# A change to a kernel

A Trainium2 kernel in raw Bass. Each change is traced through the code before it is run; then its result is given, and at the end why.

## The inputs

From the reference program:

~~~python
D_MODEL = 1024
BATCH = 1
SEQ = 512
DEPTH = 2
N_MIXERS = 2
N_A_LAYERS = (DEPTH + 1) // 2
N_B_LAYERS = DEPTH // 2
EPS = 1e-6
HG_HEADS = 6
HG_KDIM = 128
HG_VDIM = 128
HG_CHUNK = 64
HG_F = HG_HEADS * HG_KDIM
HG_V = HG_HEADS * HG_VDIM
MLA_HEADS = 6
MLA_Q_LORA = 384
MLA_KV_LORA = 256
MLA_NOPE = 128
MLA_ROPE = 64
MLA_QK = MLA_NOPE + MLA_ROPE
MLA_VDIM = 128
ROPE_THETA = 10000.0
Q_BLOCK = 128
MEM_LEN = 256
MEM_HEADS = 4
MEM_HDIM = 64
MEM_W = MEM_HEADS * MEM_HDIM
MIX_W = 768
OUT_W = MIX_W + MEM_W
HG_IN_W = 2 * HG_F + 2 * HG_V + MEM_W
MLA_IN_W = MLA_Q_LORA + MLA_KV_LORA + MLA_ROPE + MEM_W
D_FF = 2816
CONV_W = 3
DEPTH_2 = 1
CTX_LEN = 256
GRID_W = 64
W_CONV = 512
W_FNO = 512
N_FGROUPS = 4
N_HEADS = 8
HEAD_DIM = 64
W_ATTN = N_HEADS * HEAD_DIM
WIN_H = 8
WIN_W = 16
Q_BLOCK_W = 16
K_BLOCK_W = 2 * WIN_W
N_BRANCH = 3
NEG_INF = -1e30
D_IN = 4 * W_CONV + 2 * W_FNO + 4 * W_ATTN + N_BRANCH * D_MODEL
KV_LO = 4 * W_CONV + 2 * W_FNO + W_ATTN
def setup_inputs(seed=0):
    out = dict(first_inputs(seed))
    for name, value in second_inputs(seed + 1).items():
        if name != "x":
            out[name + "_2"] = value
    return out
def setup_inputs(seed=0):
    import zlib
    import numpy as np
    out = dict(_drawn_inputs(seed))
    spreads = {}
    factors = {'mix_norm_g': 3.416,
     'ffn_norm_g': 2.847,
     'mem_norm_g': 8.0,
     'mem_q_norm_g': 8.0,
     'mem_k_norm_g': 8.0,
     'conv_b': 2.941,
     'hg_lb_logits': 2.729,
     'hg_out_norm_g': 4.768,
     'mla_qa_norm_g': 8.0,
     'mla_kva_norm_g': 8.0,
     'mla_q_norm_g': 8.0,
     'mla_k_norm_g': 8.0,
     'ctx_2': 8.0,
     'c_ctx_2': 3.944,
     'norm_g_2': 5.454,
     'b_ada_2': 8.0,
     'b_in_2': 8.0,
     'b_conv_2': 64.0,
     'rpb_2': 200.0,
     'w_br_c_2': 2.769}
    for name, (base, spread) in spreads.items():
        noise = np.random.default_rng([zlib.crc32(name.encode()), seed]).standard_normal(out[name].shape)
        drawn = base * np.exp(spread * noise) if base else spread * noise
        out[name] = __import__('jax').numpy.asarray(drawn.astype(out[name].dtype))
    for name, factor in factors.items():
        out[name] = (out[name] * factor).astype(out[name].dtype)
    return out
~~~

## The kernel

This version passes the check below. Parts that the changes do not touch are left out, as marked.

~~~python
from contextlib import ExitStack
import numpy as np
import concourse.bass as bass
from concourse import mybir
from concourse.alu_op_type import AluOpType as ALU
F32, F32R, U32, I32 = mybir.dt.float32, mybir.dt.float32r, mybir.dt.uint32, mybir.dt.int32
ACT = mybir.ActivationFunctionType
AX = mybir.AxisListType.X
P, T, D, KC = 128, 512, 1024, 8
NMEM = 256
FF = 2816
FC = FF // P
HH = 6
# ... lines 14 to 70 left out
def build(nc, dr, out):
# ... lines 72 to 106 left out
    hq, hk, hb, hgate = (w(n, k, [P, HH, T]) for n, k in (("hq", 0), ("hk", 12), ("hb", 24), ("hgate", 36)))
    hv = w("hv", 48, [P, 4, HH * P])
    hA = w("hA", 60, [P, HH, T])
# ... lines 110 to 113 left out
    hS = w("hS", 24, [P, 3, HH, P])
# ... lines 115 to 120 left out
    mqn, mqr, mkn, mkr = (w("mqn", 16, [P, HH, T]), w("mqr", 28, [P, 3, T]), w("mkn", 34, [P, HH, T]),
# ... lines 122 to 124 left out
    mv = at("mv", HR, [P, 4, HH * P])
# ... lines 126 to 131 left out
    oh1, ol1 = w("oh1", 16, [P, HH, T], F32R), w("ol1", 34, [P, HH, T], F32R)
# ... lines 133 to 163 left out
    ps = nc.alloc_psum_tensor("ps", [P, 8, T], F32)
# ... lines 165 to 177 left out
    with ExitStack() as ctx:
# ... lines 179 to 191 left out
        yn_ready, hn_sq, hn_mm, hn_rstd, hn_done = (sem(n) for n in ("yn_ready", "hn_sq", "hn_mm", "hn_rstd", "hn_done"))
# ... lines 193 to 196 left out
        st_tr, st_ta, st_td, st_kv, st_s = (sem(n) for n in ("st_tr", "st_ta", "st_td", "st_kv", "st_s"))
# ... lines 198 to 304 left out
        def _(pe):
# ... lines 306 to 520 left out
                            t, u = slice(c * P, c * P + 64), slice(c * P + 64, c * P + P)
                            if k == 0:
                                last = mm(ps[:, h, c * P:(c + 1) * P], hk[:, h, c * P:(c + 1) * P], hq[:, h, c * P:(c + 1) * P],
                                          start=True, stop=True)
                            elif k < 7:
                                mm(ps[0:64, h, t], hk[:, h, t], hq[:, h, t], start=True, stop=True)
                                last = mm(ps[64:128, h, u], hk[:, h, u], hq[:, h, u], start=True, stop=True)
                            else:
                                last = mm(ps[0:64, h, u], hk[:, h, t], hq[:, h, u], start=True, stop=True)
                    last.then_inc(lv_mm, 1)
                s, b = S_Z0B + 3 + k // 2, k % 2
                if b == 0:
                    pe.wait_ge(emptied, s)
                    pe.wait_ge(lo_ready, s + 1)
                last = three(ps[:, 6 + b, :], wv(s % 2, 256, off=b * P), hv_(), 8)
                if b:
                    last.then_inc(used, 1)
            pe.wait_ge(lv_cp, 16)
            for j in range(2):
                hn_sums(H_QM0 + j, [whole("b64")])
            def key_transposes(n):
                pe.wait_ge(lv_k, 13 + n // 3)
                if n >= 2:
                    pe.wait_ge((st_ta, st_td)[n % 2], n // 2)
                for c in range(3):
                    last = nc.tensor.transpose(ps[:, n % 2, c * P:(c + 1) * P], hk[:, n, c * P:(c + 1) * P], cc("ident"))
                last.then_inc(st_tr, 1)
            def key_values(n):
                pe.wait_ge((st_ta, st_td)[n % 2], n // 2 + 1)
                if n >= 2:
                    pe.wait_ge(st_s, n - 1)
                else:
                    pe.wait_ge(emptied, S_O0)
                for c in range(3):
                    last = mm(ps[:, 6 + n % 2, c * P:(c + 1) * P], hkT[:, n, c, :], hv[:, c, n * P:(n + 1) * P],
                              start=True, stop=True)
                last.then_inc(st_kv, 1)
            def head_out(h):
                pe.wait_ge(st_s, h + 1)
                if h >= 2:
                    pe.wait_ge(ho_u, h - 1)
                    pe.wait_ge(ho_sq, h - 1)
                for c in range(4):
                    t = slice(c * P, (c + 1) * P)
                    last = mm(ps[:, 2 + h % 2, t], hv[:, c, h * P:(h + 1) * P], hA[:, h, t], start=True, stop=(c == 0))
                    if c:
                        last = mm(ps[:, 2 + h % 2, t], hS[:, c - 1, h, :], hq[:, h, t], start=False, stop=True)
                last.then_inc(ho_mm, 1)
            def head_sum(h):
                pe.wait_ge(ho_sq, h + 1)
                if h >= 2:
                    pe.wait_ge(y_lo, Y0_ORDER.index(h - 2) + 1)
                else:
                    pe.wait_ge(hn_done, H_QM0 + h + 1)
                mm(ps[:, 4 + h % 2, :], cc("ones"), sqbuf(h), start=True, stop=True).then_inc(ho_sum, 1)
            def mem_scores(n):
                t = slice(n % 4 * P, n % 4 * P + P)
                for e in range(2):
                    r = slice(64 * e, 64 * e + 64)
                    last = mm(ps[:, e, 0:NMEM], qm0[r, n // 4, t], km0[r, n // 4, :], start=True, stop=True)
                last.then_inc(e_sc, 1)
            def mem_transposes(n):
                if n == 0:
                    pe.wait_ge(st_s, HH)
                else:
                    pe.wait_ge(e_pt, n)
                for e in range(2):
                    pe.wait_ge(e_pn, 2 * n + e + 1)
                    for c in range(2):
                        last = nc.tensor.transpose(ps[:, 6, (2 * e + c) * P:(2 * e + c + 1) * P], prm0[n % 2][:, e, c * P:(c + 1) * P], cc("ident"))
                last.then_inc(e_tp, 1)
            def mem_values(n):
                t = slice(n % 4 * P, n % 4 * P + P)
                pe.wait_ge(e_pt, n + 1)
                if n == 4:
                    pe.wait_ge(y_lo, Y0_ORDER.index(6) + 1)
                for c in range(2):
                    for e in range(2):
                        h = 2 * (n // 4) + e
                        last = mm(ps[64 * e:64 * e + 64, 7, t], vm0[:, c, h * 64:(h + 1) * 64], ptm0[:, e, c, :],
# ... lines 601 to 613 stand in the diff
                if n < 6:
                    head_sum(n)
                else:
                    if n == 6:
                        pe.wait_ge(ho_u, 6)
                        pe.wait_ge(ho_sq, 6)
                        pe.wait_ge(lo_ready, S_O0 + 1)
                    out_part(S_O0, 2 * n - 12, 2 * n - 10, Y0_ORDER, y_lo, 0, y0_act)
                if n:
                    mem_transposes(n - 1)
                if n < 7:
                    pe.wait_ge(e_ex, 2 * n + 2)
                    mem_scores(n + 1)
                if n:
                    mem_values(n - 1)
            pe.wait_ge(e_ex, 16)
            out_rest(S_O0, Y0_ORDER, y_lo, 0, y0_act)
            def ffn(S_U, S_D, layer):
                slot_loop(S_U, 22, plain, raw=(2 * layer + 1, 2 * layer + 1, S_U - 1))
                pe.wait_ge(f_lo, 22 * layer + 11)
                with pe.Fori(0, 4) as i:
                    for n in range(2):
                        s = S_D + 2 * n
                        pe.wait_ge(emptied, 4 * i + (s - 2))
                        for hf in range(2):
                            pe.wait_ge(lo_ready, 4 * i + (s + hf + 1))
                            if n == 0 and hf == 1:
                                pe.wait_ge(f_lo, 22 * layer + 22)
                            par = (s + hf) % 2
                            for k in range(11):
                                for m, (a, b) in enumerate(((0, 0), (0, 1), (1, 0))):
                                    last = mm(ps[:, 4 + n, :], (whi, wlo)[a][:, par, k * P:(k + 1) * P],
                                              (gh, gl)[b][:, 11 * hf + k, :],
                                              start=(hf == 0 and k == 0 and m == 0), stop=(hf == 1 and k == 10 and m == 2))
                            last.then_inc(used, 1)
            ffn(S_U0, S_D0, 0)
            raw_slot(S_Z1, 2, 2, S_Z1 - 2)
            pe.wait_ge(emptied, S_Z1)
            pe.wait_ge(lo_ready, S_Z1 + 2)
            plain((S_Z1 + 1) % 2).then_inc(used, 1)
            for j in range(2):
                hn_sums(H_QM1 + j, [whole("b64")])
            pe.wait_ge(emptied, S_Z1 + 1)
            pe.wait_ge(lo_ready, S_Z1 + 3)
            plain(S_Z1 % 2).then_inc(used, 1)
            s = S_Z1 + 3
            pe.wait_ge(emptied, S_Z1 + 2)
            pe.wait_ge(lo_ready, s + 1)
            for b in range(2):
                last = three(ps[:, 2 * (s % 2) + b, :], wv(s % 2, 256, off=b * P), hv_(), 8)
                if b == 0:
                    hn_sums(H_C1, [whole("ones")] * 3)
            last.then_inc(used, 1)
            def job(pr, k):
                i = place(pr, k)
                bank = FB + i % 2
                s = S_UQ + 2 * pr
                if i < 2:
                    pe.wait_ge(emptied, S_Z1 + 3)
                else:
                    bp, bk = FLAT[i - 2]
                    if bk == 8:
                        pe.wait_ge(m_rs, bp + 1)
                    elif bk in (5, 6):
                        pe.wait_ge(v_ev, 2 * bp + bk - 4)
                    else:
                        pe.wait_ge(m_ev, taken(bp, bk))
                if k < 3:
                    if k == 0:
                        pe.wait_ge(lo_ready, s + 1)
                        pe.wait_ge(nl_lo, 3)
                    last = three(ps[:, bank, :], wv(s % 2, 384, off=k * P), lambda a, c: (lh, ll)[a][:, c, :], 3)
                    if k == 2:
                        last.then_inc(used, 1)
                elif k < 5:
                    if k == 3:
                        pe.wait_ge(lo_ready, s + 2)
                        pe.wait_ge(nl_lo, 5)
                    last = three(ps[:, bank, :], wv((s + 1) % 2, 512, off=(k - 3) * P), lambda a, c: (lh, ll)[a][:, 3 + c, :], 2)
                elif k < 7:
# ... lines 694 to 1035 left out
        def _(act):
# ... lines 1037 to 1092 left out
            act.wait_ge(k_in, 16)
            conv_upto(1)
            rnorm(0, ps[:, 7, :], rstdn[:], 1.0 / D, cc("e1"))
            conv_upto(2)
            for n in range(8):
                act.wait_ge(ev, 8 + n // 2 + 1)
                if n >= 2:
                    act.wait_ge(msq_added, n - 1)
                A(msq[:, n % 2, :], memT[:, n, :], ACT.Square).then_inc(msq_ready, 1)
            load_ada(3)
            load_ada(4)
            conv_upto(3)
            rnorm(1, ps[:, 4, 0:NMEM], msq[:, 2, :], 1.0 / D, cc("e1"))
            load_ada(5)
            load_ada(6)
            conv_upto(4)
            for a in range(7, 10):
                load_ada(a)
            conv_upto(5)
            load_ada(10)
            load_ada(11)
            for l in range(2):
                conv_upto(5 + l)
                for k in range(8):
                    hi(mh[l][:, k, :], wd=NMEM)
            conv_upto(7)
            def hn_sq_(r, tiles):
                for j, (wait, x) in enumerate(tiles):
                    i = HN_AT[r] + j
                    if wait:
                        wait()
                    if i >= 2:
                        act.wait_ge(hn_mm, i - 1)
                    A(sqbuf(i), x, ACT.Square).then_inc(hn_sq, 1)
            def hn_ln(r, scale, eps):
                act.wait_ge(hn_mm, HN_AT[r + 1])
                if r >= 2:
                    act.wait_ge(hn_done, r - 1)
                link(A(rst(r), ps[:, 4 + r % 2, :], ACT.Ln, bias=eps, scale=scale))
                A(rst(r), rst(r), ACT.Exp, scale=-0.5).then_inc(hn_rstd, 1)
            for l in range(2):
                conv_upto(S_M + 2 * l + 2)
                hn_sq_(H_KM + l, [(lambda: act.wait_ge(emptied, S_M + 2 * l + 1), (km0, km1)[l][:].rearrange("p a b -> p (a b)"))])
                conv_upto(S_M + 2 * l + 3)
            for l in range(2):
                hn_ln(H_KM + l, 1.0 / 64, cc("e1"))
            act.wait_ge(g_dve, 1)
            A(lbx[:, 0:18], lbx[:, 0:18], ACT.Exp).then_inc(g_act, 1)
            A(hk[:], hk[:], ACT.Sigmoid).then_inc(g_act, 1)
            A(hq[:], hq[:], ACT.Silu).then_inc(g_act, 1)
            for s in range(S_Z0B + 2, S_Z0B + 6):
                conv_upto(s)
            act.wait_ge(emptied, S_Z0B + 4)
            for j in range(2):
                hn_sq_(H_QM0 + j, [(None, qm0[:, j, :])])
            conv_upto(S_O0)
            act.wait_ge(emptied, S_Z0B + 6)
            A(hgate[:, 0:4, :], hgate[:, 0:4, :], ACT.Silu).then_inc(g_act, 1)
            def keys_by_token(n):
                act.wait_ge(st_tr, n + 1)
                A(hkT[:, n, 0:3, :], ps[:, n % 2, 0:3 * P].rearrange("p (c k) -> p c k", k=P), ACT.Copy).then_inc(st_ta, 1)
            def query_root(j):
                b = ps[:, 4 + j, :]
                act.wait_ge(hn_mm, HN_AT[H_QM0 + j + 1])
                link(A(b, b, ACT.Ln, bias=cc("e64"), scale=1.0))
                A(b, b, ACT.Exp, scale=-0.5).then_inc(hn_rstd, 1)
            def head_square(h):
                act.wait_ge(ho_mm, h + 1)
                if h >= 2:
                    act.wait_ge(ho_sum, h - 1)
                A(sqbuf(h), ps[:, 2 + h % 2, :], ACT.Square).then_inc(ho_sq, 1)
            def head_hi(h):
                act.wait_ge(y_t, h + 1)
                A(oh0[:, h, :], ps[:, 4 + h % 2, :], ACT.Copy).then_inc(y_hi, 1)
            def mem_hi(hp):
                act.wait_ge(e_pv, 4 * hp + 4)
                A(oh0[:, 6 + hp, :], ps[:, 7, :], ACT.Copy).then_inc(y_hi, 1)
            keys_by_token(0)
            act.wait_ge(emptied, S_O0)
            A(hgate[:, 4:6, :], hgate[:, 4:6, :], ACT.Silu).then_inc(g_act, 1)
# ... lines 1173 to 1180 stand in the diff
                    act.wait_ge(e_mx, n + 1)
                    if n >= 2:
                        act.wait_ge(e_tp, n - 1)
                    for e in range(2):
                        c = 2 * (n % 2) + e
                        A(prm0[n % 2][:, e, :], ps[:, e, 0:NMEM], ACT.Exp, bias=nmx[:, c:c + 1],
                          accum_out=sm[:, c:c + 1]).then_inc(e_ex, 1)
                if 1 <= n < 7:
                    head_hi(n - 1)
                if n == 5:
                    mem_hi(0)
                if n < 5:
                    head_square(n + 1)
                b = ps[:, 4 + n % 2, :]
                if n < 6:
# ... lines 1196 to 1202 stand in the diff
                conv_upto(S + 1)
                conv_upto(S + 2)
                for j in range(4):
                    conv_upto(S + j + 1)
                    for k in (2 * j, 2 * j + 1):
                        i = 8 * n + k
                        if k == 6:
                            act.wait_ge(half_taken, n // 2 + 1)
                        else:
                            act.wait_ge(emptied, S + j + 1)
                        if g:
                            hi_x(g, k)
                        act.wait_ge(sq_added, i - 1)
                        A(tb[k % 2], xT[:, k, :], ACT.Square).then_inc(sq_ready, 1)
                state["conv"] += S + 5 < NS
            out_proj(S_O0, 1, "ffn0")
            nc.scalar.preload_act_table_set("natural_log_exp_and_others")
            rnorm(2, ps[:, 7, :], rstdn[:], 1.0 / D, cc("e1"))
            def ffn_up(S, layer):
                cw, cb = VOFF[f"cw{layer}"], VOFF[f"cb{layer}"]
                b0 = 22 * layer
                conv_upto(S + 1)
                act.wait_ge(hi_ready, S + 2)
                with act.Fori(0, 11) as i:
                    for u in range(2):
                        s = S + u
                        par = s % 2
                        conv(s + 2, i)
                        act.wait_ge(f_lo, 2 * i + b0)
                        for ab in range(2):
                            act.wait_ge(f_sc, 4 * i + (2 * b0 + 2 * u + ab + 1))
                            col = cb + 22 * ab + u
                            wc = cw + 88 + 22 * ab + u
                            A(scr[:, 2 * u + ab, :], ps[:, 2 * par + ab, :], ACT.Identity, bias=vec[:, bass.ds(2 * i + col, 1)],
                              scale=vec[:, bass.ds(2 * i + wc, 1)]).then_inc(f_acc, 1)
                        act.wait_ge(f_conv, 2 * i + (b0 + u + 1))
                        A(scr[:, 2 * u, :], scr[:, 2 * u, :], ACT.Silu).then_inc(f_silu, 1)
                        act.wait_ge(f_g, 2 * i + (b0 + u + 1))
                        A(gh[:].rearrange("p c t -> p (c t)")[:, bass.ds((2 * i + u) * T, T)], scr[:, 2 * u, :],
                          ACT.Copy).then_inc(f_hi, 1)
                state["conv"] = S + 24
            def ffn_down(S, n, g=None):
                for k in range(8):
                    for j in (1, 2):
                        conv_upto(S + 2 * k + j)
                    act.wait_ge(emptied, S + 2 * k + 2)
                    if g:
                        hi_x(g, k)
                    i = 8 * n + k
                    act.wait_ge(sq_added, i - 1)
                    A(tb[k % 2], xT[:, k, :], ACT.Square).then_inc(sq_ready, 1)
                state["conv"] += 1
            ffn_up(S_U0, 0)
            ffn_down(S_D0, 2, "mix1")
            act.wait_ge(used, S_Z1)
            act.dma_start(posi[:], bass.AP(tensor=dr["pos"].tensor, offset=0, ap=[[0, P], [1, T]])).then_inc(pos_in, 16)
            nc.scalar.preload_act_table_set("natural_log_exp_and_others")
            rnorm(3, ps[:, 7, :], rstdn[:], 1.0 / D, cc("e1"))
            act.wait_ge(hi_ready, S_Z1 + 2)
            conv_upto(S_Z1 + 2)
            for j, dst in enumerate((sinT, cosT)):
                act.wait_ge(rp_d, j + 1)
                A(dst[:], posf[:, j, :], ACT.Sin).then_inc(rp_a, 1)
            nc.scalar.preload_act_table_set("natural_log_exp_and_others")
            def lat_hi(c):
                A(lh[:, c - 2, :], z1[:, c, :], ACT.Copy, scale=vv("qa", c - 2) if c < 5 else vv("kva", c - 5)).then_inc(nl_hi, 1)
            def hn_square(i, x):
                act.wait_ge(hn_mm, i - 1)
                A(sqbuf(i), x, ACT.Square).then_inc(hn_sq, 1)
            i0 = HN_AT[H_QM1]
            act.wait_ge(emptied, S_Z1 + 1)
            hn_square(i0, z1[:, 0, :])
            hn_square(i0 + 1, z1[:, 1, :])
            conv_upto(S_Z1 + 3)
            act.wait_ge(emptied, S_Z1 + 2)
            lat_hi(2)
            lat_hi(3)
            for j in range(2):
                hn_ln(H_QM1 + j, 1.0, cc("e64"))
            i0 = HN_AT[H_C1]
# ... lines 1283 to 1478 left out
        def _(dve):
# ... lines 1480 to 1599 left out
            l3 = vv("lb", 0, 18).rearrange("p (r h) -> p r h", h=HH)
            mxl, e3, sl = lbx[:, 18:24], lbx[:, 0:18].rearrange("p (r h) -> p r h", h=HH), lbt
            link(TT(mxl, l3[:, 0, :], l3[:, 1, :], ALU.max))
            link(TT(mxl, mxl, l3[:, 2, :], ALU.max))
            TT(e3, l3, mxl.unsqueeze(1).to_broadcast([P, 3, HH]), ALU.subtract).then_inc(g_dve, 1)
            take_z0(S_Z0B)
            dve.wait_ge(g_act, 1)
            link(TT(sl, e3[:, 0, :], e3[:, 1, :], ALU.add))
            link(TT(sl, sl, e3[:, 2, :], ALU.add))
            link(V.reciprocal(sl, sl))
            link(TT(lbt, e3[:, 0, :], sl, ALU.mult))
            link(TS(oml, lbt, -1.0, 1.0, ALU.mult, ALU.add))
            dve.wait_ge(g_act, 2)
            for h in range(HH):
                last = TS(hb[:, h, :], hk[:, h, :], oml[:, h:h + 1], lbt[:, h:h + 1], ALU.mult, ALU.add)
            last.then_inc(g_dve, 1)
            dve.wait_ge(g_dve, 2)
            TS(hk[:], hb[:], -1.0, 1.0, ALU.mult, ALU.add).then_inc(g_dve, 1)
            take_z0(S_Z0B + 1)
            take_z0(S_Z0B + 2)
            SC = float(P) ** -0.5
            dve.wait_ge(g_act, 3)
            for k in range(8):
                for hf in range(2):
                    dve.wait_ge(lv_mm, 2 * k + hf + 1)
                    if k == 0:
                        for h in range(3 * hf, 3 * hf + 3):
                            last = STT(out=hA[:, h, :].rearrange("p (c t) -> p c t", t=P), in0=ps[:, h, :].rearrange("p (c t) -> p c t", t=P),
                                       scalar=SC, in1=cc("ident").unsqueeze(1).to_broadcast([P, 4, P]), op0=ALU.mult, op1=ALU.mult)
                        last.then_inc(lv_cp, 1)
                        q = hq[:, 3 * hf:3 * hf + 3, :]
                        STT(out=q, in0=q, scalar=SC, in1=hb[:, 3 * hf:3 * hf + 3, :], op0=ALU.mult, op1=ALU.mult).then_inc(lv_q, 1)
                        continue
                    h = 1 << k - 1
                    if k > 1:
                        dve.wait_ge(lv_t, 2 * k + hf - 3)
                    right = pairs(hq, hf, h)[:, :, h:2 * h]
                    TT(right, right, spread(pairs(hb, hf, h)[:, :, h - 1:h], h), ALU.mult).then_inc(lv_q, 1)
                    n, l = 64 // h, 7 - k
                    msk = cc("lvl", 64 * l, 64).bitcast(U32).rearrange("p (g t) -> p g t", t=h)
                    src = ps[:, 3 * hf:3 * hf + 3, :].rearrange("p a t -> p (a t)").rearrange("p (c g t) -> p c g t", c=12, t=2 * h)[:, :, :, h:2 * h]
                    dst = hA[:, 3 * hf:3 * hf + 3, :].rearrange("p a t -> p (a t)").rearrange("p (c g t) -> p c g t", c=12, t=2 * h)[:, :, :, h:2 * h]
                    V.copy_predicated(dst, msk.unsqueeze(1).to_broadcast([P, 12, n, h]), src).then_inc(lv_cp, 1)
                if k % 2:
                    take_z0(S_Z0B + 3 + k // 2)
            dve.wait_ge(lv_t, 14)
            link(V.tensor_copy(chunk_decay.rearrange("p (h c) -> p h c", c=4), hb[:].rearrange("p h (c t) -> p h c t", t=P)[:, :, :, P - 1]))
            def keys_by_token(n):
                dve.wait_ge(st_tr, n + 1)
                V.tensor_copy(hkT[:, n, 0:3, :], ps[:, n % 2, 0:3 * P].rearrange("p (c k) -> p c k", k=P)).then_inc(st_td, 1)
            def states(n):
                dve.wait_ge(st_kv, n + 1)
                for c in range(3):
                    kvp = ps[:, 6 + n % 2, c * P:(c + 1) * P]
                    if c == 0:
                        ins = copy(hS[:, 0, n, :], kvp)
                    else:
                        ins = STT(out=hS[:, c, n, :], in0=hS[:, c - 1, n, :], scalar=chunk_decay[:, n * 4 + c:n * 4 + c + 1], in1=kvp,
                                  op0=ALU.mult, op1=ALU.add)
                    if c < 2:
                        link(ins)
                ins.then_inc(st_s, 1)
            def query_norm(j):
                dve.wait_ge(hn_rstd, H_QM0 + j + 1)
                STT(out=qm0[:, j, :], in0=qm0[:, j, :], scalar=vv("mq0"), in1=ps[:, 4 + j, :], op0=ALU.mult, op1=ALU.mult).then_inc(hn_done, 1)
            def gated(h):
                dve.wait_ge(ho_mm, h + 1)
                if h in (0, 4):
                    dve.wait_ge(g_act, 4 + h // 4)
                if h >= 2:
                    dve.wait_ge(y_t, h - 1)
                dve.wait_ge(ho_sq, h + 1)
                TT(tb[h % 2], ps[:, 2 + h % 2, :], hgate[:, h, :], ALU.mult).then_inc(ho_u, 1)
            def head_norm(h):
                b = ps[:, 4 + h % 2, :]
                dve.wait_ge(ho_rs, h + 1)
                dve.wait_ge(ho_u, h + 1)
                STT(out=b, in0=tb[h % 2], scalar=vv("hgo"), in1=b, op0=ALU.mult, op1=ALU.mult).then_inc(y_t, 1)
            def low(k, bank_, n):
                dve.wait_ge(y_hi, n + 1)
                TT(ol0[:, k, :], ps[:, bank_, :], oh0[:, k, :].bitcast(F32), ALU.subtract).then_inc(y_lo, 1)
            keys_by_token(1)
            states(0)
# ... lines 1683 to 1700 stand in the diff
                    dve.wait_ge(e_ex, 2 * n + 2)
                    link(V.reciprocal(rc[:, c:c + 2], sm[:, c:c + 2]))
                    for e in range(2):
                        x = prm0[n % 2][:, e, :]
# ... lines 1705 to 1721 stand in the diff
                dve.wait_ge(sq_ready, sq_count[s])
                dve.wait_ge(raw_ready[s % 2], 16 * (s // 2 + 1))
                V.tensor_copy(whi[:, s % 2, :], wraw[:, s % 2, :]).then_inc(hi_ready, 1)
            sq_count = {S_O0 + 5: 16, S_D0 + 17: 24, S_O1 + 5: 32, S_D1 + 17: 40}
            def out_proj(S, n, gate=None, nx=None, g=None):
                def use(k):
                    if g:
                        lo_x(nx, g, k)
                    add_sq(n, k)
                def update(s, k):
                    x = xT[:, k, :]
                    if gate is None:
                        return TT(x, x, bank(s, k % 2), ALU.add)
                    return STT(out=x, in0=bank(s, k % 2), scalar=gate(k), in1=x, op0=ALU.mult, op1=ALU.add)
                for j in range(3):
                    empty(S + j)
                    update(S + j, 2 * j)
                    update(S + j, 2 * j + 1).then_inc(emptied, 1)
                    for k in (2 * j - 2, 2 * j - 1):
                        if k >= 0:
                            use(k)
                for k in (4, 5):
                    use(k)
                dve.wait_ge(half_used, n // 2 + 1)
                update(S + 3, 6).then_inc(half_taken, 1)
                use(6)
                empty(S + 3)
                update(S + 3, 7).then_inc(emptied, 1)
                use(7)
                if S + 5 < NS:
                    round_slot(S + 5)
            out_proj(S_O0, 1, nx=1, g="ffn0")
            def ffn_up(S, layer):
                cw = VOFF[f"cw{layer}"]
                b0 = 22 * layer
                dve.wait_ge(rstd_ready, 2 * layer + 3)
                with dve.Fori(0, 11) as i:
                    for u in range(2):
                        s = S + u
                        par = s % 2
                        n = 2 * b0 + 2 * u
                        a, b = scr[:, 2 * u, :], scr[:, 2 * u + 1, :]
                        pa, pb = ps[:, 2 * par, :], ps[:, 2 * par + 1, :]
                        dve.wait_ge(used, 2 * i + (s + 1))
                        TT(pa, pa, rstdn[:], ALU.mult).then_inc(f_sc, 1)
                        TT(pb, pb, rstdn[:], ALU.mult).then_inc(f_sc, 1)
                        def tap(dst, src, d, col, sm_):
                            STT(out=dst[:, d:T], in0=src[:, 0:T - d], scalar=vec[:, bass.ds(2 * i + col, 1)], in1=dst[:, d:T],
                                op0=ALU.mult, op1=ALU.add).then_inc(sm_, 1)
                        dve.wait_ge(f_acc, 4 * i + (n + 1))
                        tap(a, pa, 1, cw + 44 + u, f_tap)
                        dve.wait_ge(f_acc, 4 * i + (n + 2))
                        tap(b, pb, 1, cw + 44 + 22 + u, f_tap)
                        dve.wait_ge(f_tap, 4 * i + (n + 1))
                        tap(a, pa, 2, cw + u, f_conv)
                        dve.wait_ge(f_tap, 4 * i + (n + 2))
                        tap(b, pb, 2, cw + 22 + u, emptied)
                        dve.wait_ge(f_silu, 2 * i + (b0 + u + 1))
                        dve.wait_ge(emptied, 2 * i + (s + 1))
                        TT(a, a, b, ALU.mult).then_inc(f_g, 1)
                        dve.wait_ge(f_hi, 2 * i + (b0 + u + 1))
                        sl_ = bass.ds((2 * i + u) * T, T)
                        TT(gl[:].rearrange("p c t -> p (c t)")[:, sl_], a,
                           gh[:].rearrange("p c t -> p (c t)")[:, sl_].bitcast(F32), ALU.subtract).then_inc(f_lo, 1)
            def ffn_down(S, n, nx=None, g=None):
                def use(k):
                    if g:
                        lo_x(nx, g, k)
                    add_sq(n, k)
                dve.wait_ge(f_lo, 22 * (n // 2))
                for k in range(8):
                    empty(S + 2 * k + 1)
                    x = xT[:, k, :]
                    TT(x, x, ps[:, 4 + k % 2, :], ALU.add).then_inc(emptied, 2)
                    if k:
                        use(k - 1)
                use(7)
                round_slot(S + 17)
            ffn_up(S_U0, 0)
            ffn_down(S_D0, 2, 2, "mix1")
# ... lines 1802 to 2207 left out
~~~

## The check

Each version is built for the chip and then run in the instruction-level simulator with its race detector on. The run must end, and the outputs must be finite and agree with the reference within bounds. A version can fail by a data race, a semaphore race, a deadlock, NaN or inf, wrong values, a read of memory that it has not written, or a refusal by the build. The simulator fills memory that was never written with NaN and refuses most reads of bytes that still belong to an earlier tile. The race detector takes semaphore waits and drains, with what follows from them, as order. Queue order serves between TensorE's matmuls and transposes, except in the row-tile case below; on another engine it does not order a compute instruction's write after an earlier compute instruction's read, whatever the distance. It also counts as data races, when nothing orders them, two engines on one PSUM bank and 32-partition quadrant, reads included; two matmuls from different row tiles of one tiling mode into one bank and quadrant; and two Pool instructions in which different Q7 cores both read or both write the same 16 partitions, the cores being counted from each operand's start partition. A wait on an engine's compute instruction covers its earlier compute instructions. Most reads of SBUF or PSUM bytes last written under another tensor's name are refused, padding included.

## Change 1, to the kernel above

~~~diff
--- before.py
+++ after.py
@@ -601,13 +601,17 @@
                                   start=(c == 0), stop=(c == 1))
                 last.then_inc(e_pv, 1)
             key_transposes(0)
-            for n in range(HH):
-                if n + 1 < HH:
-                    key_transposes(n + 1)
+            for n in range(3):
+                key_transposes(n + 1)
                 key_values(n)
+            key_transposes(4)
             head_out(0)
+            key_values(3)
+            key_transposes(5)
             pe.wait_ge(hn_done, H_QM0 + 2)
             mem_scores(0)
+            key_values(4)
+            key_values(5)
             for n in range(9):
                 if n < 5:
                     head_out(n + 1)
@@ -1173,8 +1177,8 @@
             nc.scalar.preload_act_table_set("natural_log_exp_and_others")
             keys_by_token(2)
             query_root(0)
+            query_root(1)
             keys_by_token(4)
-            query_root(1)
             head_square(0)
             for n in range(9):
                 if n < 8:
@@ -1196,7 +1200,7 @@
                     act.wait_ge(ho_sum, n + 1)
                     link(A(b, b, ACT.Ln, bias=cc("e1"), scale=1.0 / P))
                     A(b, b, ACT.Exp, scale=-0.5).then_inc(ho_rs, 1)
-                if n == 4:
+                if n == 5:
                     conv_upto(S_O0 + 1)
             mem_hi(1)
             def out_proj(S, n, g=None):
@@ -1683,18 +1687,19 @@
             keys_by_token(3)
             states(1)
             keys_by_token(5)
+            query_norm(0)
+            query_norm(1)
             states(2)
-            query_norm(0)
             states(3)
-            query_norm(1)
+            gated(0)
             states(4)
-            states(5)
-            gated(0)
             for n in range(9):
                 if n < 8:
                     c = 2 * (n % 2)
                     dve.wait_ge(e_sc, n + 1)
                     V.tensor_reduce(nmx[:, c:c + 2], ps[:, 0:2, 0:NMEM], AX, ALU.max, negate=True).then_inc(e_mx, 1)
+                if n == 0:
+                    states(5)
                 if 1 <= n < 7:
                     head_norm(n - 1)
                 if n < 8:
@@ -1705,17 +1710,18 @@
                         TS(x, x, rc[:, c + e:c + e + 1], None, ALU.mult).then_inc(e_pn, 1)
                 if n < 5:
                     gated(n + 1)
-                if 1 <= n < 6:
-                    low(n - 1, 4 + (n - 1) % 2, n - 1)
                 if n == 5:
+                    low(4, 4, 4)
                     low(6, 7, 5)
-                if n == 6:
-                    low(5, 5, 6)
                 if n:
                     dve.wait_ge(e_tp, n)
                     if n >= 2:
                         dve.wait_ge(e_pv, n - 1)
                     V.tensor_copy(ptm0[:].rearrange("p e c t -> p (e c t)"), ps[:, 6, :]).then_inc(e_pt, 1)
+                if 1 <= n < 5:
+                    low(n - 1, 4 + (n - 1) % 2, n - 1)
+                if n == 6:
+                    low(5, 5, 6)
             low(7, 7, 7)
             def round_slot(s):
                 dve.wait_ge(used, s - 1)
~~~

### Trace

1. Hunks in order.
- PE preamble: `key_transposes` and `key_values` interleaved anew; `head_out(0)` and `mem_scores(0)` now precede the last key_values. Banks 0, 1, 2, 6, 7; st_tr, st_ta, st_td, st_kv, st_s.
- ACT: `query_root(1)` moves ahead of `keys_by_token(4)`. Banks 0 and 5; hn_rstd, st_ta.
- ACT: `conv_upto(S_O0 + 1)` moves from n == 4 to n == 5.
- DVE preamble: both `query_norm` calls move up behind `keys_by_token(5)`, and `gated(0)` goes ahead of `states(4)`. hn_done, ho_u, st_s.
- DVE loop: `states(5)` goes inside n == 0, after the reduce.
- DVE loop: `low` calls move behind the ptm0 copy, except low(4) and low(6) at n == 5. y_lo, e_pt.

2. Deadlock question for the PE preamble. The new PE order is kt0, kt1, kv0, kt2, kv1, kt3, kv2, kt4, ho0, kv3, kt5, wait hn_done, ms0, kv4, kv5. kv3 waits st_td >= 2 (DVE copies 1 and 3) and st_s >= 2 (states 0 and 1). DVE issues keys(1), states(0), keys(3), states(1) before keys(5), so both are reachable. kt5 waits st_td >= 2, already met. keys(5) on DVE waits st_tr >= 6, given by kt5. Then query_norm(0) and (1) wait hn_rstd, given by `query_root` on ACT, which waits only hn_mm from the earlier hn_sums. hn_done reaches H_QM0 + 2 and ms0 issues. kv4 needs st_ta >= 3 and st_s >= 3 (states(2), fed by kv2). kv5 needs st_td >= 3 and st_s >= 4 (states(3), fed by kv3). gated(0) needs ho_mm 1 and ho_sq 1, the latter from head_square(0) after keys(4) on ACT, which needs st_tr >= 5. All have sources; no cycle.

3. `states(5)` inside the loop. DVE first waits e_sc >= 1, from ms0, which precedes kv5 on PE; ms0 does not need st_s. kv5 follows, st_kv reaches 6, states(5) runs, and `mem_transposes(0)` waits st_s >= HH before it writes bank 6. head_out(5) waits st_s >= 6 at PE n == 4. This closes by those waits.

4. Moved `low` calls. At DVE n = 1 the order is head_norm(0), e_tp >= 1, ptm0 copy, low(0). PE n = 1 issues head_out(2), head_sum(1) (waiting hn_done), then mem_transposes(0), which gives e_tp 1. PE n = 2's head_sum(2) waits y_lo >= 1, from low(0). At n = 2 DVE waits e_pv >= 1, from mem_values(0) at PE n = 1, which waits e_pt >= 1. No loop. At n = 5 PE's mem_values(4) waits for low(6); that is issued before DVE's e_tp >= 5 wait, while low(6) needs y_hi 6 from mem_hi(0), fed by e_pv 4 from PE n = 4. The sequence 0, 1, 2, 3, 4, 6, 5, 7 is kept, so the y_lo indices hold.

5. `conv_upto(S_O0 + 1)` at ACT n == 5: PE wants `lo_ready, S_O0 + 2` in `out_rest`, after its n == 5 work. ACT at n == 5 waits ho_sum 6, given by PE's head_sum(5) at n == 5, and mem_hi(0), given by e_pv 4; both come before PE's wait. The body of conv_upto is left out; nothing printed makes the later place circular.

6. PSUM banks 0 and 1 at `mem_scores(0)`. It writes `ps[:, e, 0:NMEM]`, that is banks 0 and 1, columns 0 to 255, all partitions. The last earlier users are kt4 in bank 0 with its reader ACT keys_by_token(4), which reads `ps[:, n % 2, 0:3 * P]`, and kt5 in bank 1 with its reader DVE keys_by_token(5). Formerly kv4 and kv5 stood before ms0, and their first line, `pe.wait_ge((st_ta, st_td)[n % 2], n // 2 + 1)`, made PE wait st_ta >= 3 and st_td >= 3. Those waits now come after ms0. Does another path order the two copies before ms0?

7. Bank 1: ms0 waits `hn_done, H_QM0 + 2`, incremented by DVE query_norm(1). On DVE that comes after keys_by_token(5), and a wait on an engine's compute instruction covers its earlier compute instructions. Bank 1 is covered.

8. Bank 0: query_norm(1) waits `hn_rstd, H_QM0 + 2`, which comes from the Exp of query_root(1) on ACT. In the former order keys_by_token(4) stood before query_root(1), so the chain would have covered it. Now the ACT order is keys(2), query_root(0), query_root(1), keys(4), so hn_rstd fires before keys(4) and covers only st_ta 1 and 2. Other PE waits before ms0: kt4 waits st_ta >= 2 (copy 2); ho0 waits st_s >= 1; kv3 waits st_td >= 2 and st_s >= 2; kt5 waits st_td >= 2. None names st_ta 3. The DVE work before query_norm(1), namely keys 1, 3, 5, states 0, 1 and query_norm(0), takes nothing from ACT's keys(4). No path is left.

9. Consequence: the PE matmul of ms0 with e = 0 writes bank 0, partitions 0 to 127, columns 0 to 255, while ACT may still read columns 0 to 383 of that bank for hkT head 4. The Trainium skill's PSUM page calls one bank and quadrant accessed by two engines at the same time an error rather than a stall. If ms0 lands early, hkT for head 4 also takes scores in place of keys. kv4's st_ta >= 3 wait comes too late to help.

10. Remaining places: query_root uses banks 4 and 5, and head_sum(0) and (1) write them only after hn_done. head_out(0) writes bank 2, last read by DVE under lv_cp 16, which PE waited for. kv4 writes bank 6 after st_s >= 3, so states(2) has read it. These close.

11. Weighing: no cycle, no unwritten read and no build-level change was found. The unordered pair ACT keys_by_token(4) against PE mem_scores(0) on bank 0 exists on every schedule in the order the detector counts, and wrong values would only follow from it. The forecast is a data race on PSUM bank 0.

Verdict before the run: it fails with a data race (chance of passing: 4 in 100).

### Result

The version failed with a data race.

~~~text
PsumBankConflict: PSUM bank conflict (core 0): PE WRITE(ps) and the earlier Activation READ(ps) both use PSUM bank 0, partitions 0-31, and nothing orders them: the earlier instruction is Activation instruction #99 and engine PE is only synchronized with Activation instructions through #98.
Prior Instruction I-7422 : ACT Activation wait:S[st_tr]>=5 out=[dt.float32@hk_76_set+2048:[[3072, 128], [1, 384]]] in=[dt.float32@ps_set:[[4096, 128], [1, 384]], 0, 1, 0] func=ActivationFunctionType.Copy  update:S[st_ta]++1
Current Instruction I-2042 :  PE Matmult wait:S[hn_done]>=4 out=[dt.float32@ps_set:[[4096, 128], [1, 256]]] in=[dt.float32@km0_82_set:[[512, 64], [1, 256]], dt.float32@qm0_81_set:[[1024, 64], [1, 128]]] start_tensor_calc=True stop_tensor_calc=True tile_size=(64, 128) tile_position=(0, 0) 
~~~

## Trying a fix

Step 8 found this. Activation #99, `I-7422`, which waits `st_tr` for 5, is `keys_by_token(4)`; PE `I-2042`, which waits `hn_done` for 4, is `mem_scores(0)` with e = 0. The #98 is the Exp of `query_root(1)`. PE needs `st_ta` at 3 first.

~~~diff
--- before.py
+++ after.py
@@ -610,4 +610,5 @@
             key_transposes(5)
             pe.wait_ge(hn_done, H_QM0 + 2)
+            pe.wait_ge(st_ta, 3)
             mem_scores(0)
             key_values(4)
~~~

The third `st_ta` increment belongs to `keys_by_token(4)`, so bank 0 is read before the scores replace it. That copy needs only `key_transposes(4)`, issued earlier on PE, and `query_root(1)`, so no cycle forms. Bank 1 stays covered through `hn_done`. A second fault may hide in left-out placements, since `key_values(4)` and `key_values(5)` now overlap the first softmax; the printed waits close, which makes passing likely. Chance of passing: 87 in 100.

The patched version passed the check.

The pass confirms that `pe.wait_ge(st_ta, 3)` supplies the missing order; the patched version was not run on a chip. The patch cures the fault and keeps every line of the change. It gives up only the overlap of `mem_scores(0)` with the last ACT key copy. The pass answers the doubt about left-out placements for the simulator.

## Why change 1 failed

The deciding rule is that two engines may not use one PSUM bank and 32-partition quadrant without order; it comes from the check and the Trainium skill's PSUM page. Before the change two things protected bank 0: `key_values(4)` carried its `st_ta` wait ahead of `mem_scores(0)`, and the hn_done chain passed through the copy. That page reports PSUM_COLLISION and wrong colliding reads on trn2, so the fault is real on a chip whenever the accesses overlap.

The trace in hindsight. The forecast was right. Steps 6 to 8 decided it: they paired bank 0 with its last reader, closed bank 1, and compared the waits that remained.

Step 5 rests on the left-out body of `conv_upto`. The patched version keeps the moved `low` calls, `states(5)` inside the loop and the later `conv_upto(S_O0 + 1)`, so its pass settles the deadlock questions of steps 4 and 5 for the simulator. It also keeps the PE order of steps 2 and 3, with `mem_scores(0)` ahead of `key_values(4)` and `key_values(5)`, and adds one wait to it, so that order too ran to its end.

To carry over. When a matmul is moved ahead of another on the same queue, list the waits the overtaken one carried and check each earlier reader of the written bank against those that remain. When another engine's instructions are reordered too, check whether its semaphore chain still comes after that reader.
